# A change to a kernel

A Trainium2 kernel in Tile for eight cores. Each change is traced through the code before it is run; then its result is given, and at the end why.

## The inputs

From the reference program:

~~~python
D_MODEL = 1024
BATCH = 1
SEQ = 512
DEPTH = 2
GRID_W = 64
CTX_LEN = 256
EPS = 1e-6
N_Q_HEADS = 8
N_KV_HEADS = 2
HEAD_DIM = 64
Q_PER_KV = N_Q_HEADS // N_KV_HEADS
ATTN_WIDTH = N_Q_HEADS * HEAD_DIM
KV_WIDTH = N_KV_HEADS * HEAD_DIM
Q_BLOCK = 128
ROPE_THETA = 10000.0
POOL_WINDOWS = (2, 4, 8, 16)
POOL_GROUP = 128
POOL_WIDTH = POOL_GROUP * len(POOL_WINDOWS)
SG_GROUPS = 4
SG_GROUP_WIDTH = 128
SG_CHUNK = 128
SG_WIDTH = SG_GROUPS * SG_GROUP_WIDTH
CONV_WIDTH = 512
CONV_K = 3
EVEN_IN = ATTN_WIDTH + 2 * KV_WIDTH + POOL_WIDTH
ODD_IN = 2 * SG_WIDTH + 3 * CONV_WIDTH
MIX_WIDTH = ATTN_WIDTH + POOL_WIDTH
N_GROUPS = 4
EXPERTS_PER_GROUP = 4
N_EXPERTS = N_GROUPS * EXPERTS_PER_GROUP
TOP_K = 2
D_EXPERT = 256
kernel_name = 'hybrid_diffusion_attn_pool_sgmlp_conv_hmoe'
~~~

The reference program's inputs, by name, type and shape, before any split over the cores:

~~~text
x: bfloat16 [1, 512, 1024]
c: bfloat16 [1, 1024]
ctx: bfloat16 [1, 256, 1024]
c_ctx: bfloat16 [1024]
mod_w: bfloat16 [2, 1024, 6144]
mod_b: bfloat16 [2, 6144]
norm1_g: bfloat16 [2, 1024]
norm2_g: bfloat16 [2, 1024]
even_w_in: bfloat16 [1, 1024, 1280]
q_gain: bfloat16 [1, 64]
k_gain: bfloat16 [1, 64]
pool_w: bfloat16 [1, 4, 128, 128]
pool_scale: bfloat16 [1, 512]
even_w_out: bfloat16 [1, 1024, 1024]
odd_w_in: bfloat16 [1, 1024, 2560]
sg_gain: bfloat16 [1, 4, 128]
sg_w: bfloat16 [1, 4, 128, 128]
sg_b: bfloat16 [1, 4, 128]
conv_w: bfloat16 [1, 3, 1, 512]
odd_w_out: bfloat16 [1, 1024, 1024]
router_g_w: bfloat16 [2, 1024, 4]
router_g_b: bfloat16 [2, 4]
router_e_w: bfloat16 [2, 1024, 16]
router_e_b: bfloat16 [2, 16]
w_gate: bfloat16 [2, 16, 1024, 256]
w_up: bfloat16 [2, 16, 1024, 256]
w_down: bfloat16 [2, 16, 256, 1024]
~~~

## The kernel

This version passes the check below. Parts that the changes do not touch are left out, as marked.

~~~python
import numpy as np
import ml_dtypes
import concourse.bass as bass
from concourse import mybir
from concourse.kernels.custom_comms import mesh
AF = mybir.ActivationFunctionType
ALU = mybir.AluOpType
AX = mybir.AxisListType
BF = mybir.dt.bfloat16
F32 = mybir.dt.float32
G = [list(range(8))]
EPS = 1e-6
LNEXP = "natural_log_exp_and_others"
# ... lines 14 to 22 left out
def _consts():
    ident = np.eye(128)
    bd = np.kron(np.eye(2), np.full((64, 64), 1.0 / 64))
# ... lines 26 to 35 left out
    ones = np.ones((128, 128))
    cb = np.concatenate([ident, bd, rot, ones_d, e, ones], axis=1).astype(ml_dtypes.bfloat16)
# ... lines 38 to 47 left out
    for r in range(8):
        tok = 64 * r - 8 + np.arange(80)
        pool[r, :80] = (tok >= 0) & (tok < 512)
        for g, w in enumerate((2, 4, 8, 16)):
            t = 64 * r + np.arange(64)
            lo = np.clip(t - w // 2, 0, 512)
            hi = np.clip(t + w - w // 2, 0, 512)
# ... lines 55 to 60 left out
def kernel(tc, ins, outs):
    nc = tc.nc
    V, S, P, T, SY = nc.vector, nc.scalar, nc.gpsimd, nc.tensor, nc.sync
# ... lines 64 to 70 left out
    def sb(name, bufs=1):
        cm = tc.sbuf_pool(name=name, bufs=bufs)
        return cm
    with sb("main") as mp, nc.allow_low_precision("bf16 intermediates"), nc.allow_non_contiguous_dma("small tables"):
        S.preload_act_table_set(LNEXP)
        pid = SY.partition_id()
        pidA = S.partition_id()
        pidP = P.partition_id()
        pidV = V.partition_id()
        def tile(shape, dt, name, bufs=None):
            if name[:2] in ("e0", "e1"):
                name = "e" + name[2:]
            return mp.tile(shape, dt, name=name, tag=name, **({} if bufs is None else {"bufs": bufs}))
# ... lines 84 to 88 left out
        RING = 13
        gates = {}
        pending_gate = []
        def gate(name):
            pending_gate.append(name)
        def open_gate(name, inst):
            for i in gates.get(name, ()):
                tc.add_manual_dep(i, inst.ins.name, mybir.DependencyInfo(mybir.DependencyClass.Sync, mybir.DependencyReason.DATA), reason="weights behind an exchange")
        def wload(out_ap, in_ap):
            i = SY.dma_start(out=out_ap, in_=in_ap).ins
            if len(chain) >= DEPTH:
                tc.add_manual_dep(i, chain[-DEPTH].name, mybir.DependencyInfo(mybir.DependencyClass.Sync, mybir.DependencyReason.DATA), reason="bounded DMA queue")
            chain.append(i)
            while pending_gate:
                gates.setdefault(pending_gate.pop(), []).append(i)
        def wload_k(out_t, in_ap, n=2):
            src = in_ap.rearrange("(k p) n -> p k n", p=128)
            for k in range(0, 8, n):
                wload(out_t[:, k : k + n, :], src[:, k : k + n, :])
        def wslot(name, k=8):
            return mp.tile([128, k, 4096 // k], BF, name=name, tag="wring", bufs=RING)
# ... lines 110 to 117 stand in the diff
        cb = tile([128, 768], BF, "cb")
        SY.dma_start(out=cb[:], in_=cb_d[:, :])
        ident, bd, rotm, ones_d, emat, ones = (cb[:, 128 * i : 128 * (i + 1)] for i in range(6))
        mwA = mp.tile([128, 8, 256], BF, name="mwA", tag="e_hT")
        wload_k(mwA, ins["mod_w"][0, :, bass.ds(pid * 256, 256)], 4)
        vt2 = tile([96, 128], BF, "vt2")
        SY.dma_start(out=vt2[:], in_=ins["mod_b"].rearrange("l (k p) -> (l k) p", p=128))
        vt3 = tile([54, 128], BF, "vt3")
        SY.dma_start(out=vt3[0:16, :], in_=ins["norm1_g"].rearrange("l (k p) -> (l k) p", p=128))
        SY.dma_start(out=vt3[16:32, :], in_=ins["norm2_g"].rearrange("l (k p) -> (l k) p", p=128))
        for i, nm in ((0, "q_gain"), (1, "k_gain")):
            SY.dma_start(out=vt3[32 + i : 33 + i, :].rearrange("a (h d) -> a h d", h=2), in_=ins[nm][0:1, :].unsqueeze(1).to_broadcast([1, 2, 64]))
        SY.dma_start(out=vt3[34:38, :], in_=ins["pool_scale"].rearrange("l (k p) -> (l k) p", p=128))
        SY.dma_start(out=vt3[38:50, :], in_=ins["conv_w"][0, :, 0, :].rearrange("w (k p) -> (w k) p", p=128))
        wi = ins["even_w_in"][0]
# ... lines 133 to 135 left out
        SY.dma_start(out=rope[:], in_=rope_d[bass.ds(pid, 1), :, :].rearrange("a p n -> (a p) n"))
        wq = wslot("wq")
        wload_k(wq, wi[:, 0:512])
# ... lines 139 to 141 left out
        SY.dma_start(out=ptab[:], in_=pool_d[bass.ds(pid, 1), :].to_broadcast([128, 336]))
        poolw = tile([128, 4, 128], BF, "poolw")
        SY.dma_start(out=poolw[:], in_=ins["pool_w"][0].rearrange("g c d -> c g d"))
        gate("kv")
        mwB = wslot("mwB")
        wload_k(mwB, ins["mod_w"][0, :, bass.ds(pid * 512 + 2048, 512)])
        wo0p, wo0a = wslot("wo0p", 4), wslot("wo0a", 4)
        wo = ins["even_w_out"][0]
        for j in range(4):
            wload(wo0p[:, j, :], wo[512 + 128 * j : 640 + 128 * j, :])
        for hf in range(2):
            wload(wo0a[64 * hf : 64 * hf + 64, :, :], wo[256 * hf : 256 * hf + 256, :].rearrange("(k p) n -> p k n", p=64))
        wo0 = [wo0a[:, i, :] for i in range(4)] + [wo0p[:, i, :] for i in range(4)]
# ... lines 155 to 165 left out
        def load_moe(l):
# ... lines 167 to 173 left out
            for e in range(2):
                for m in range(2):
                    wload(d[:, 2 * e + m, :], ins["w_down"][l, e, 128 * m : 128 * m + 128, :])
            wg.append(g[:].rearrange("p (e k) n -> p e k n", e=2))
            wu.append(u[:].rearrange("p (e k) n -> p e k n", e=2))
            wd.append(d[:].rearrange("p (e m) n -> p e m n", e=2))
        load_moe(0)
        mwL = []
        for hf in range(2):
            t_ = mp.tile([128, 8, 384], BF, name=f"mwL{hf}", tag="wring", bufs=RING)
            wload_k(t_, ins["mod_w"][1, :, bass.ds(pid * 768 + 384 * hf, 384)], 4)
            mwL.append(t_)
        sgw = tile([64, 4, 128], BF, "sgw")
        SY.dma_start(out=sgw[:], in_=ins["sg_w"][0, :, bass.ds((pid % 2) * 64, 64), :].rearrange("g p q -> p g q"))
        sgb = tile([1, 4, 64], BF, "sgb")
        SY.dma_start(out=sgb[:], in_=ins["sg_b"][0:1, :, bass.ds((pid % 2) * 64, 64)])
        sgg = tile([64, 512], BF, "sgg")
        SY.dma_start(out=sgg[:], in_=ins["sg_gain"][0:1].rearrange("a g c -> a (g c)").to_broadcast([64, 512]))
        w1 = ins["odd_w_in"][0]
        wi1 = {}
        for lo in (512, 1024, 2048, 0, 1536):
            wi1[lo] = wslot(f"wi1_{lo}")
            if lo == 0:
                for q in range(4):
                    gate(f"a2a0{q}")
                    wload(wi1[lo][:, 2 * q : 2 * q + 2, :], w1[256 * q : 256 * q + 256, lo : lo + 512].rearrange("(k p) n -> p k n", p=128))
            else:
                wload_k(wi1[lo], w1[:, lo : lo + 512])
        wo1 = []
        for hf in range(2):
            t_ = wslot(f"wo1_{hf}", 4)
# ... lines 205 to 210 stand in the diff
        V.memset(epst[:], EPS)
        mxz = tile([128, 4, 64], BF, "mxz")
        P.memset(mxz[:], 0.0)
        zr = tile([128, 10, 4, 2], F32, "zr")
        P.memset(zr[:], 0.0)
        z = tile([128, 4, 66], F32, "z")
        P.memset(z[:], 0.0)
        vs = tile([128, 6, 2, 65], BF, "vs")
        P.memset(vs[:], 1.0)
        kvall = tile([128, 2, 8, 96], BF, "kvall")
        mAr = tile([128, 8, 4], F32, "mAr")
        rcv = {"B": tile([128, 8, 4], F32, "rcvB"), "L": tile([128, 8, 6], F32, "rcvL")}
        cc_open = []
        def cc_begin(outs_, n):
            if cc_open:
                cc_open.pop().__exit__(None, None, None)
            cm = tc.collective(replica_groups=G, shared_outs=outs_, sems=n)
            cc = cm.__enter__()
            cc_open.append(cm)
            return cc, list(cc.sems)
        def xch(ccs, out_ap, in_ap, pattern="R P f -> S P R f", a2a=False):
            cc, free = ccs
            sem = free.pop(0)
            kw = {"rearrange" if a2a else "repeat": pattern}
            inc = cc.remote_dma_broadcast_einops(out_ap, in_ap, remote_sem=sem, **kw)
            cc.wait_inc(sem, inc, acquire=[out_ap])
        ccA = cc_begin([mAr[:], kvall[:], rcv["B"][:]], 3)
        pp = tc.psum_pool(name="ps", bufs=1)
        pspool = pp.__enter__()
        def bank(tag, shape, dt, name):
# ... lines 241 to 246 stand in the diff
        def bt(ap, n=8):
            return ap.unsqueeze(2).to_broadcast([128, n, 64])
        xT = tile([128, 8, 64], F32, "xT")
        mix0 = tile([128, 8, 64], BF, "mix0")
        mod1 = tile([128, 2, 16], F32, "mod1")
        mB = tile([128, 32], F32, "mB")
# ... lines 253 to 259 stand in the diff
        ce = tile([128, 16], F32, "ce")
        S.activation(out=ce[:], in_=ct[:], func=AF.Exp, scale=-1.0)
        V.tensor_scalar_add(out=ce[:], in0=ce[:], scalar1=1.0)
        V.reciprocal(out=ce[:], in_=ce[:])
        sc = tile([128, 16], BF, "sc")
        V.tensor_mul(out=sc[:], in0=ct[:], in1=ce[:])
        scv = sc[:].rearrange("p (v k) -> p k v", v=2)
        xn = mp.tile([112, 1024], BF, name="xn", tag="e_yr1")
        ss = tile([112, 1], F32, "ss")
        S.activation(out=xn[:], in_=xr[:], func=AF.Square, scale=1.0 / 32.0, accum_out=ss[:])
# ... lines 270 to 311 stand in the diff
            for k in range(8):
                T.matmul(ps[:, 0:32], lhsT=wkv[:, k, c0 : c0 + 128], rhs=aC[:, k, :], start=False, stop=k == 7, skip_group_check=True)
        kg, qg = vc[:, 33:34], vc[:, 32:33]
        k_sq = tile([128, 96], BF, "k_sq")
# ... lines 316 to 322 stand in the diff
        k_l1 = tile([128, 96], F32, "k_l1")
        rsqrt(k_l1[:], prk[:, 0, 0:96], k_l0[:])
        t1 = tile([128, 64], F32, "k_t1")
        t2 = tile([128, 64], F32, "k_t2")
        V.scalar_tensor_tensor(out=t1[:], in0=psk[:, 32:96], scalar=kg, in1=cos, op0=ALU.mult, op1=ALU.mult)
        V.tensor_mul(out=t2[:], in0=prk[:, 1, 0:64], in1=sin)
        V.tensor_add(out=t1[:], in0=t1[:], in1=t2[:])
        S.copy(out=kvT[:, 1, :], in_=psvv[:])
# ... lines 331 to 361 stand in the diff
                T.matmul(psp[:, g, 64:80], lhsT=wp[:, k, 128 * g : 128 * g + 128], rhs=aH[:, k, :], start=False, stop=k == 7, skip_group_check=True)
# ... lines 363 to 369 stand in the diff
        s2 = tile([128, 4, 80], F32, "s2")
        s4 = tile([128, 3, 80], F32, "s4")
        s8 = tile([128, 2, 80], F32, "s8")
        s16 = tile([128, 1, 80], F32, "s16")
        P.tensor_add(out=s2[:, :, 1:79], in0=pm[:, :, 0:78], in1=pm[:, :, 1:79])
        P.tensor_add(out=s4[:, :, 2:78], in0=s2[:, 1:4, 1:77], in1=s2[:, 1:4, 3:79])
        P.tensor_add(out=s8[:, :, 4:76], in0=s4[:, 1:3, 2:74], in1=s4[:, 1:3, 6:78])
        P.tensor_add(out=s16[:, :, 8:72], in0=s8[:, 1:2, 4:68], in1=s8[:, 1:2, 12:76])
        dd = tile([128, 4, 64], F32, "dd")
        db = tile([128, 4, 64], BF, "db")
# ... lines 380 to 443 stand in the diff
            for j, (t_, c0_) in enumerate(w):
                for k in range(8):
                    T.matmul(ps[:, j : j + 1], lhsT=t_[:, k, c0_ : c0_ + 128], rhs=sc[:, k : k + 1], start=k == 0, stop=k == 7)
            snd = tile([128, n], F32, "snd" + key)
            V.tensor_copy(out=snd[:], in_=ps[:])
# ... lines 449 to 461 stand in the diff
                for i, m in enumerate(ms):
                    T.matmul(ps[:, k, :], lhsT=w[m][:, 128 * k : 128 * k + 128], rhs=mix[:, m, :], start=k + i == 0, stop=False, skip_group_check=True)
            return ps
        def proj_rest(ps, w, mix, ms, h, g, name):
            tmp = tile([128, 8, 64], F32, "o_tmp")
            hn = tile([128, 8, 64], F32, name)
            for hf in range(2):
                c = slice(4 * hf, 4 * hf + 4)
                for k in range(4 * hf, 4 * hf + 4):
                    for i, m in enumerate(ms):
                        T.matmul(ps[:, k, :], lhsT=w[m][:, 128 * k : 128 * k + 128], rhs=mix[:, m, :], start=False, stop=i == len(ms) - 1, skip_group_check=True)
            for hf in range(2):
                c = slice(4 * hf, 4 * hf + 4)
                V.tensor_mul(out=tmp[:, c], in0=ps[:, c], in1=bt(g[:, c], 4))
                V.tensor_add(out=hn[:, c], in0=tmp[:, c], in1=h[:, c])
            return hn
        class Norm:
            def __init__(self, A, B, tag):
                self.A, self.B = A, B
                self.sq = tile([128, 8, 64], BF, "n_sq")
                self.hA = tile([128, 8, 64], F32, "n_hA")
                self.ps = bank(tag, [128, 64], F32, "n_ps")
            def stats(self, h, lo, hi):
                S.activation(out=self.sq[:, lo:hi], in_=h[:, lo:hi], func=AF.Square)
                for k in range(lo, hi):
                    T.matmul(self.ps[:], lhsT=ones_d, rhs=self.sq[:, k, :], start=k == 0, stop=k == 7)
            def scale(self, h, lo, hi):
                V.tensor_mul(out=self.hA[:, lo:hi], in0=h[:, lo:hi], in1=bt(self.A[:, lo:hi], hi - lo))
            def finish(self, sent=None):
                l0 = tile([128, 64], F32, "n_l0")
                l1 = tile([128, 64], F32, "n_l1")
                rsqrt(l1[:], self.ps[:], l0[:])
                t = tile([128, 8, 64], BF, "n_t")
                for hf in range(2):
                    c = slice(4 * hf, 4 * hf + 4)
                    V.tensor_mul(out=self.hA[:, c], in0=self.hA[:, c], in1=l1[:].unsqueeze(1).to_broadcast([128, 4, 64]))
                    self.last = V.tensor_add(out=t[:, c], in0=self.hA[:, c], in1=bt(self.B[:, c], 4))
                    if sent is not None:
                        sent(hf, t)
                return t
        def moe_buffers(l):
# ... lines 503 to 529 stand in the diff
            V.memset(ep[:], -1e30)
            V.tensor_copy(out=gp[:, 0:4], in_=pl[:, 0:4])
            g8 = tile([64, 8], F32, "e_g8")
# ... lines 533 to 537 left out
            S.activation(out=ge[:], in_=gp[:, 0:4], func=AF.Exp, bias=gm[:], accum_out=gs[:])
# ... lines 539 to 541 left out
            V.tensor_mul(out=em[:], in0=pl[:, 4:20].rearrange("p (g e) -> p g e", g=4), in1=goh[:].unsqueeze(2).to_broadcast([64, 4, 4]))
            V.tensor_reduce(out=ep[:, 0:4], in_=em[:].rearrange("p g e -> p e g"), axis=AX.X, op=ALU.add)
# ... lines 544 to 548 left out
            S.activation(out=ee[:], in_=ep[:, 0:4], func=AF.Exp, bias=nme[:])
            S.preload_act_table_set(SILU)
            we = tile([64, 4], F32, "e_we")
            ws = tile([64, 1], F32, "e_ws")
            V.scalar_tensor_tensor(out=we[:], in0=ep[:, 0:4], scalar=e8[:, 1:2], in1=ee[:], op0=ALU.is_ge, op1=ALU.mult, accum_out=ws[:])
            V.tensor_mul(out=ws[:], in0=ws[:], in1=gs[:])
            V.reciprocal(out=ws[:], in_=ws[:])
# ... lines 556 to 568 stand in the diff
                sg = tile([128, 512], BF, "e_sg", bufs=2)
# ... lines 570 to 575 stand in the diff
            gu(0, 1, 1)
            act(0, 1)
            gu(1, 0, 0)
            gu(1, 0, 1)
            bcast(1)
            act(1, 0)
# ... lines 582 to 606 stand in the diff
            down(0, (0, 1, 2))
            down(0, (3,))
            send(0)
            down(1, (0, 1, 2, 3))
            send(1)
            down(2, (0, 1, 2, 3))
            send(2)
# ... lines 614 to 628 stand in the diff
        h2 = tile([128, 8, 64], F32, "h2")
        nrm2 = []
        def piece0(q, pq):
            if q == 0:
                mod_add(mL, 48, "L")
                for c0, v0 in ((8, 8), (32, 24)):
                    V.scalar_tensor_tensor(out=mL[:, c0 : c0 + 8], in0=mL[:, c0 : c0 + 8], scalar=1.0, in1=vc[:, v0 : v0 + 8], op0=ALU.add, op1=ALU.mult)
                nrm2.append(Norm(mL[:, 8:16], mL[:, 0:8], "W"))
            for i in range(2):
# ... lines 638 to 656 stand in the diff
            for j in range(4):
# ... lines 658 to 668 stand in the diff
            c = slice(128 * g, 128 * g + 128)
            S.activation(out=vsq[:, c], in_=pv[:, c], func=AF.Square, scale=128.0 ** -0.5, accum_out=vms[:, g : g + 1])
        pvg = tile([64, 512], F32, "pvg")
        V.tensor_mul(out=pvg[:], in0=pv[:], in1=sgg[:])
        vl0 = tile([64, 4], F32, "vl0")
        vl1 = tile([64, 4], F32, "vl1")
        rsqrt(vl1[:], vms[:], vl0[:])
        hx = tile([128, 4, 64], F32, "hx")
        S.copy(out=hx[:], in_=phx)
# ... lines 678 to 684 stand in the diff
        V.tensor_copy(out=ze[:, :, 0:1], in_=z[:, :, 1:2])
        V.tensor_copy(out=ze[:, :, 1:2], in_=z[:, :, 64:65])
        xch(c2, zr[:, 1:9].rearrange("p r a b -> p r (a b)"), ze[:].rearrange("p a b -> p (a b)"))
# ... lines 688 to 743 stand in the diff
~~~

## The check

Each version is built for the chip and then run in the instruction-level simulator with its race detector on. The run must end, and the outputs must be finite and agree with the reference within bounds. A version can fail by a data race, a semaphore race, a deadlock, NaN or inf, wrong values, a read of memory that it has not written, or a refusal by the build. The simulator fills memory that was never written with NaN and refuses most reads of bytes that still belong to an earlier tile. Tile gives a tile its slot at its first write; tiles of one tag take their slots in the order in which the code first writes them, while other ready work may be reordered; a deadlock over slots is found when the kernel is built.

## Change 1, to the kernel above

~~~diff
--- before.py
+++ after.py
@@ -110,8 +110,8 @@
         xr = mp.tile([112, 1024], BF, name="xr", tag="e_yr0")
         S.dma_start(out=xr[0:64, :], in_=ins["x"][0, bass.ds(pidA * 64, 64), :])
         S.dma_start(out=xr[64:96, :], in_=ins["ctx"][0])
-        S.dma_start(out=xr[96:104, :], in_=ins["x"][0, bass.ds(((pidA + 1) % 8) * 64, 8), :])
-        S.dma_start(out=xr[104:112, :], in_=ins["x"][0, bass.ds(((pidA + 7) % 8) * 64 + 56, 8), :])
+        P.dma_start(out=xr[96:104, :], in_=ins["x"][0, bass.ds(((pidP + 1) % 8) * 64, 8), :])
+        P.dma_start(out=xr[104:112, :], in_=ins["x"][0, bass.ds(((pidP + 7) % 8) * 64 + 56, 8), :])
         vt1 = tile([16, 128], BF, "vt1")
         SY.dma_start(out=vt1[0:8, :], in_=ins["c"][0].rearrange("(k p) -> k p", p=128))
         SY.dma_start(out=vt1[8:16, :], in_=ins["c_ctx"][:].rearrange("(k p) -> k p", p=128))
@@ -205,6 +205,7 @@
             for j in range(4):
                 wload(t_[:, j, :], ins["odd_w_out"][0, 512 * hf + 128 * j : 512 * hf + 128 * j + 128, :])
                 wo1.append(t_[:, j, :])
+        gate("vn")
         load_router(1)
         load_moe(1)
         epst = tile([128, 1], F32, "epst")
@@ -241,6 +242,10 @@
             return pspool.tile(shape, dt, name=name, tag=tag)
         def pair(tag, name):
             return pspool.tile([128, 2, 512], F32, name=name, tag=tag)
+        def warm(n):
+            wt = bank("W", [128, 512], F32, "warm")
+            for _ in range(n):
+                T.matmul(wt[:], lhsT=ident, rhs=cb[:, 0:512], start=True, stop=True)
         def rsqrt(out_ap, in_ap, tmp_ap):
             S.activation(out=tmp_ap, in_=in_ap, func=AF.Ln, bias=epst[0 : in_ap.shape[0], :])
             S.activation(out=out_ap, in_=tmp_ap, func=AF.Exp, scale=-0.5)
@@ -253,7 +258,7 @@
         mL = tile([128, 48], F32, "mL")
         vb = tile([128, 96], F32, "vb")
         vc = tile([128, 50], F32, "vc")
-        pst = bank("s0", [128, 16], BF, "pst")
+        pst = bank("s2", [128, 16], BF, "pst")
         T.transpose(pst[:], vt1[:], ident[0:16, 0:16])
         ct = tile([128, 16], F32, "ct")
         V.tensor_copy(out=ct[:], in_=pst[:])
@@ -270,42 +275,52 @@
         rs0 = tile([112, 1], F32, "rs0")
         rs = tile([112, 1], F32, "rs")
         rsqrt(rs[:], ss[:], rs0[:])
-        V.tensor_scalar_mul(out=xn[:], in0=xr[:], scalar1=rs[:])
-        psm = bank("s1", [128, 2, 2], F32, "psm")
+        psv2 = bank("d0", [128, 96], BF, "psv2")
+        psv3 = bank("d1", [128, 50], BF, "psv3")
+        psm = bank("s2", [128, 2, 2], F32, "psm")
         for j in range(2):
             for k in range(8):
                 T.matmul(psm[:, j, :], lhsT=mwA[:, k, 128 * j : 128 * j + 128], rhs=scv[:, k, :], start=k == 0, stop=k == 7)
         mAs = tile([128, 4], F32, "mAs")
         V.tensor_copy(out=mAs[:], in_=psm[:].rearrange("p a b -> p (a b)"))
         xch(ccA, mAr[:], mAs[:])
-        pxn = bank("s2", [128, 8, 112], BF, "pxn")
-        for k in range(8):
-            T.transpose(pxn[:, k, :], xn[:, 128 * k : 128 * k + 128], ident[0:112, 0:112])
-        psv2 = bank("s0", [128, 96], BF, "psv2")
         T.transpose(psv2[:], vt2[:], ident[0:96, 0:96])
         V.tensor_copy(out=vb[:], in_=psv2[:])
-        psv3 = bank("s1", [128, 50], BF, "psv3")
         T.transpose(psv3[:], vt3[0:50, :], ident[0:50, 0:50])
         V.tensor_copy(out=vc[:], in_=psv3[:])
+        V.tensor_scalar_mul(out=xn[:], in0=xr[:], scalar1=rs[:])
+        pxo = bank("d2", [128, 8, 64], BF, "pxo")
+        pxc = bank("s2", [128, 8, 32], BF, "pxc")
+        pxh = bank("W", [128, 8, 16], BF, "pxh")
+        for k in range(8):
+            T.transpose(pxo[:, k, :], xn[0:64, 128 * k : 128 * k + 128], ident[0:64, 0:64])
+        for k in range(8):
+            T.transpose(pxc[:, k, :], xn[64:96, 128 * k : 128 * k + 128], ident[64:96, 64:96])
+        for k in range(8):
+            T.transpose(pxh[:, k, :], xn[96:112, 128 * k : 128 * k + 128], ident[96:112, 96:112])
         V.tensor_add(out=mod1[:], in0=mAr[:].rearrange("p r (t v) -> p v (r t)", v=2), in1=vb[:, 0:16].unsqueeze(1).to_broadcast([128, 2, 16]))
         V.scalar_tensor_tensor(out=mod1[:, :, 8:16], in0=mod1[:, :, 8:16], scalar=1.0, in1=vc[:, 0:8].unsqueeze(1).to_broadcast([128, 2, 8]), op0=ALU.add, op1=ALU.mult)
         aO = tile([128, 8, 64], BF, "aO")
         aC = tile([128, 8, 32], BF, "aC")
         aH = tile([128, 8, 16], BF, "aH")
-        def modulate(eng, dst, k, lo, hi, v):
-            if eng is S:
-                S.activation(out=dst[:, k, :], in_=pxn[:, k, lo:hi], func=AF.Identity, scale=mod1[:, v, 8 + k : 9 + k], bias=mod1[:, v, k : k + 1])
-            else:
-                V.tensor_scalar(out=dst[:, k, :], in0=pxn[:, k, lo:hi], scalar1=mod1[:, v, 8 + k : 9 + k], scalar2=mod1[:, v, k : k + 1], op0=ALU.mult, op1=ALU.add)
-        for k in range(8):
-            modulate(V, aO, k, 0, 64, 0)
-            modulate(S, aC, k, 64, 96, 1)
+        aO32 = tile([128, 8, 64], F32, "aO32")
+        for lo in (0, 4):
+            c = slice(lo, lo + 4)
+            V.tensor_mul(out=aO32[:, c], in0=pxo[:, c], in1=bt(mod1[:, 0, 8 + lo : 12 + lo], 4))
+            V.tensor_add(out=aO[:, c], in0=aO32[:, c], in1=bt(mod1[:, 0, lo : lo + 4], 4))
+        aH32 = tile([128, 8, 16], F32, "aH32")
+        V.tensor_mul(out=aH32[:], in0=pxh[:], in1=mod1[:, 0, 8:16].unsqueeze(2).to_broadcast([128, 8, 16]))
+        V.tensor_add(out=aH[:], in0=aH32[:], in1=mod1[:, 0, 0:8].unsqueeze(2).to_broadcast([128, 8, 16]))
+        def modulate(dst, lo, hi, v):
+            for k in range(8):
+                S.activation(out=dst[:, k, :], in_=pxc[:, k, lo:hi], func=AF.Identity, scale=mod1[:, v, 8 + k : 9 + k], bias=mod1[:, v, k : k + 1])
+        modulate(aC, 0, 32, 1)
         kvT = tile([128, 2, 96], BF, "kvT")
         qT = tile([128, 4, 64], BF, "qT")
         pm = tile([128, 4, 80], F32, "pm")
         cos, sin = rope[:, 0:64], rope[:, 64:128]
-        psk = bank("s0", [128, 96], F32, "psk")
-        psvv = bank("s1", [128, 96], F32, "psvv")
+        psk = bank("d0", [128, 96], F32, "psk")
+        psvv = bank("d1", [128, 96], F32, "psvv")
         for ps, c0 in ((psk, 0), (psvv, 128)):
             for k in range(8):
                 T.matmul(ps[:, 32:96], lhsT=wkv[:, k, c0 : c0 + 128], rhs=aO[:, k, :], start=k == 0, stop=k == 7, skip_group_check=True)
@@ -316,7 +331,7 @@
         S.activation(out=k_sq[:], in_=psk[:], func=AF.Square)
         gk = tile([128, 64], BF, "gk")
         V.tensor_scalar_mul(out=gk[:], in0=psk[:, 32:96], scalar1=kg)
-        prk = pair("d0", "prk")
+        prk = pair("d2", "prk")
         T.matmul(prk[:, 0, 0:96], lhsT=bd, rhs=k_sq[:], start=True, stop=True)
         T.matmul(prk[:, 1, 0:64], lhsT=rotm, rhs=gk[:], start=True, stop=True)
         k_l0 = tile([128, 96], F32, "k_l0")
@@ -331,31 +346,76 @@
         V.scalar_tensor_tensor(out=kvT[:, 0, 0:32], in0=psk[:, 0:32], scalar=kg, in1=k_l1[:, 0:32], op0=ALU.mult, op1=ALU.mult)
         open_gate("kv", V.tensor_mul(out=kvT[:, 0, 32:96], in0=t1[:], in1=k_l1[:, 32:96]))
         xch(ccA, kvall[:], kvT[:], "R P a f -> S P a R f")
-        psq = bank("s2", [128, 4, 64], F32, "psq")
-        for j in range(4):
-            for k in range(8):
-                for h in range(2):
-                    c0 = 256 * h + 64 * j
-                    T.matmul(psq[64 * h : 64 * h + 64, j, :], lhsT=wq[:, k, c0 : c0 + 64], rhs=aO[:, k, :], start=k == 0, stop=k == 7)
-        for k in range(8):
-            modulate(S, aH, k, 96, 112, 0)
+        psq = [bank(tg, [128, 2, 64], F32, "psq") for tg in ("W", "s2")]
         q_sq = tile([128, 4, 64], BF, "q_sq")
-        S.activation(out=q_sq[:], in_=psq[:], func=AF.Square)
         gq = tile([128, 4, 64], BF, "gq")
-        V.tensor_scalar_mul(out=gq[:], in0=psq[:], scalar1=qg)
-        prq = pair("d1", "prq")
-        T.matmul(prq[:, 0, 0:256], lhsT=bd, rhs=q_sq[:].rearrange("p a b -> p (a b)"), start=True, stop=True)
-        T.matmul(prq[:, 1, 0:256], lhsT=rotm, rhs=gq[:].rearrange("p a b -> p (a b)"), start=True, stop=True)
         q_l0 = tile([128, 256], F32, "q_l0")
         q_l1 = tile([128, 256], F32, "q_l1")
-        rsqrt(q_l1[:], prq[:, 0, 0:256], q_l0[:])
         q1 = tile([128, 4, 64], F32, "q_t1")
         q2 = tile([128, 4, 64], F32, "q_t2")
-        V.scalar_tensor_tensor(out=q1[:], in0=psq[:], scalar=qg, in1=cos.unsqueeze(1).to_broadcast([128, 4, 64]), op0=ALU.mult, op1=ALU.mult)
-        V.tensor_mul(out=q2[:], in0=prq[:, 1, 0:256].rearrange("p (a b) -> p a b", a=4), in1=sin.unsqueeze(1).to_broadcast([128, 4, 64]))
-        V.tensor_add(out=q1[:], in0=q1[:], in1=q2[:])
-        V.tensor_mul(out=qT[:].rearrange("p a b -> p (a b)"), in0=q1[:].rearrange("p a b -> p (a b)"), in1=q_l1[:])
-        psp = bank("s0", [128, 4, 80], F32, "psp")
+        fl = lambda ap: ap.rearrange("p a b -> p (a b)")
+        prq = []
+        for hq in range(2):
+            for j in range(2):
+                for k in range(8):
+                    for h in range(2):
+                        c0 = 256 * h + 64 * (2 * hq + j)
+                        T.matmul(psq[hq][64 * h : 64 * h + 64, j, :], lhsT=wq[:, k, c0 : c0 + 64], rhs=aO[:, k, :], start=k == 0, stop=k == 7)
+        for hq in range(2):
+            c = slice(2 * hq, 2 * hq + 2)
+            f = slice(128 * hq, 128 * hq + 128)
+            S.activation(out=q_sq[:, c], in_=psq[hq][:], func=AF.Square)
+            V.tensor_scalar_mul(out=gq[:, c], in0=psq[hq][:], scalar1=qg)
+            V.scalar_tensor_tensor(out=q1[:, c], in0=psq[hq][:], scalar=qg, in1=cos.unsqueeze(1).to_broadcast([128, 2, 64]), op0=ALU.mult, op1=ALU.mult)
+            pr = pair(f"d{hq}", "prq")
+            T.matmul(pr[:, 0, 0:128], lhsT=bd, rhs=fl(q_sq[:, c]), start=True, stop=True)
+            T.matmul(pr[:, 1, 0:128], lhsT=rotm, rhs=fl(gq[:, c]), start=True, stop=True)
+            rsqrt(q_l1[:, f], pr[:, 0, 0:128], q_l0[:, f])
+            V.tensor_mul(out=q2[:, c], in0=pr[:, 1, 0:128].rearrange("p (a b) -> p a b", a=2), in1=sin.unsqueeze(1).to_broadcast([128, 2, 64]))
+            V.tensor_add(out=q1[:, c], in0=q1[:, c], in1=q2[:, c])
+            V.tensor_mul(out=fl(qT[:, c]), in0=fl(q1[:, c]), in1=q_l1[:, f])
+        nm = tile([128, 2, 128], BF, "nm")
+        pT = tile([128, 4, 768], BF, "pT")
+        on = tile([128, 2, 2, 64], BF, "on")
+        kflat = kvall[:, 0].rearrange("p r t -> p (r t)")
+        vflat = kvall[:, 1].rearrange("p r t -> p (r t)")
+        qflat = qT[:].rearrange("p a b -> p (a b)")
+        stt = {}
+        def blk(b):
+            half, kv = b // 2, b % 2
+            return half, slice(64 * kv, 64 * kv + 64), slice(128 * half, 128 * half + 128)
+        def at_S(b):
+            half, rows, q_ = blk(b)
+            pss = pair(f"d{b % 3}", "pss")
+            T.matmul(pss[:, 0, :], lhsT=qflat[rows, q_], rhs=kflat[rows, 0:512], start=True, stop=True)
+            T.matmul(pss[:, 1, 0:256], lhsT=qflat[rows, q_], rhs=kflat[rows, 512:768], start=True, stop=True)
+            V.tensor_reduce(out=mxz[:, b, 0:1], in_=fl(pss[:])[:, 0:768], axis=AX.X, op=ALU.max, negate=True)
+            stt[b] = pss
+        def at_M(b):
+            half, rows, q_ = blk(b)
+            mx = stt[b][rows, 1, 384:512]
+            T.matmul(mx, lhsT=mxz[:, b, :], rhs=ident, start=True, stop=True)
+            S.copy(out=nm[rows, half, :], in_=mx)
+        def at_T(b):
+            half, rows, q_ = blk(b)
+            pT_ = fl(stt[b][:])
+            for t in range(6):
+                T.matmul(pT_[:, 128 * t : 128 * t + 128], lhsT=kflat[rows, 128 * t : 128 * t + 128], rhs=qflat[rows, q_], start=t % 4 == 0, stop=False, skip_group_check=True)
+            for lo, n in ((0, 4), (512, 2)):
+                T.matmul(pT_[:, lo : lo + 128 * n].rearrange("p (n q) -> p n q", n=n), lhsT=emat[rows, :], rhs=nm[rows, half : half + 1, :].to_broadcast([64, n, 128]), start=False, stop=True, skip_group_check=True)
+            S.activation(out=pT[:, b, :], in_=pT_[:, 0:768], func=AF.Exp, scale=0.125)
+        def at_V(b, po):
+            half, rows, q_ = blk(b)
+            for t in range(6):
+                T.matmul(po[:, half, b % 2, :], lhsT=pT[:, b, 128 * t : 128 * t + 128], rhs=vs[:, t, b % 2, :], start=t == 0, stop=t == 5)
+        def at_N(half, po):
+            rc = tile([128, 2, 1], F32, f"rc{half}")
+            V.reciprocal(out=rc[:], in_=po[:, half, :, 64:65])
+            V.tensor_mul(out=on[:, half], in0=po[:, half, :, 0:64], in1=rc[:].to_broadcast([128, 2, 64]))
+            pot_ = bank("W", [128, 128], BF, "pot_")
+            T.transpose(pot_[:], on[:, half].rearrange("p v d -> p (v d)"), ident)
+            V.tensor_copy(out=mix0[:, 2 * half : 2 * half + 2, :], in_=pot_[:].rearrange("p (a b) -> p a b", a=2))
+        psp = bank("W", [128, 4, 80], F32, "psp")
         for g in range(4):
             for k in range(8):
                 T.matmul(psp[:, g, 0:64], lhsT=wp[:, k, 128 * g : 128 * g + 128], rhs=aO[:, k, :], start=g + k == 0, stop=k == 7, skip_group_check=True)
@@ -363,7 +423,7 @@
         mask = ptab[:, 0:80]
         V.tensor_mul(out=pm[:, :, 8:80], in0=psp[:, :, 0:72], in1=mask[:, 8:80].unsqueeze(1).to_broadcast([128, 4, 72]))
         V.tensor_mul(out=pm[:, :, 0:8], in0=psp[:, :, 72:80], in1=mask[:, 0:8].unsqueeze(1).to_broadcast([128, 4, 8]))
-        pxr = bank("s1", [128, 8, 64], BF, "pxr")
+        pxr = bank("s2", [128, 8, 64], BF, "pxr")
         for k in range(8):
             T.transpose(pxr[:, k, :], xr[0:64, 128 * k : 128 * k + 128], ident[0:64, 0:64])
         S.copy(out=xT[:], in_=pxr[:])
@@ -380,64 +440,26 @@
         for g, s_ in enumerate((s2, s4, s8, s16)):
             P.tensor_mul(out=dd[:, g, :], in0=s_[:, 0, 8:72], in1=ptab[:, 80 + 64 * g : 144 + 64 * g])
         P.tensor_sub(out=db[:], in0=dd[:], in1=pm[:, :, 8:72])
-        nm = tile([128, 2, 128], BF, "nm")
-        pT = tile([128, 4, 768], BF, "pT")
-        on = tile([128, 2, 2, 64], BF, "on")
-        kflat = kvall[:, 0].rearrange("p r t -> p (r t)")
-        vflat = kvall[:, 1].rearrange("p r t -> p (r t)")
-        qflat = qT[:].rearrange("p a b -> p (a b)")
-        stt = {}
-        def blk(b):
-            half, kv = b // 2, b % 2
-            return half, slice(64 * kv, 64 * kv + 64), slice(128 * half, 128 * half + 128)
-        def at_S(b):
-            half, rows, q_ = blk(b)
-            pss = pair(f"d{b % 2}", "pss")
-            T.matmul(pss[:, 0, :], lhsT=qflat[rows, q_], rhs=kflat[rows, 0:512], start=True, stop=True)
-            T.matmul(pss[:, 1, 0:256], lhsT=qflat[rows, q_], rhs=kflat[rows, 512:768], start=True, stop=True)
-            V.tensor_reduce(out=mxz[:, b, 0:1], in_=pss[:].rearrange("p a b -> p (a b)")[:, 0:768], axis=AX.X, op=ALU.max, negate=True)
-            stt[b] = pss
-        def at_T(b):
-            half, rows, q_ = blk(b)
-            pa, pb_ = bank("s0", [128, 4, 128], F32, "psTa"), bank("s1", [128, 2, 128], F32, "psTb")
-            for t in range(6):
-                o = pa[:, t, :] if t < 4 else pb_[:, t - 4, :]
-                T.matmul(o, lhsT=kflat[rows, 128 * t : 128 * t + 128], rhs=qflat[rows, q_], start=t % 4 == 0, stop=False, skip_group_check=True)
-            mx = stt[b][rows, 1, 384:512]
-            T.matmul(mx, lhsT=mxz[:, b, :], rhs=ident, start=True, stop=True)
-            S.copy(out=nm[rows, half, :], in_=mx)
-            for o, n in ((pa, 4), (pb_, 2)):
-                T.matmul(o[:], lhsT=emat[rows, :], rhs=nm[rows, half : half + 1, :].to_broadcast([64, n, 128]), start=False, stop=True, skip_group_check=True)
-            S.activation(out=pT[:, b, 0:512], in_=pa[:].rearrange("p a b -> p (a b)"), func=AF.Exp, scale=0.125)
-            S.activation(out=pT[:, b, 512:768], in_=pb_[:].rearrange("p a b -> p (a b)"), func=AF.Exp, scale=0.125)
-        def at_V(b, po):
-            half, rows, q_ = blk(b)
-            for t in range(6):
-                T.matmul(po[:, half, b % 2, :], lhsT=pT[:, b, 128 * t : 128 * t + 128], rhs=vs[:, t, b % 2, :], start=t == 0, stop=t == 5)
-        def at_N(half, po):
-            rc = tile([128, 2, 1], F32, f"rc{half}")
-            V.reciprocal(out=rc[:], in_=po[:, half, :, 64:65])
-            V.tensor_mul(out=on[:, half], in0=po[:, half, :, 0:64], in1=rc[:].to_broadcast([128, 2, 64]))
-            pot_ = bank("W", [128, 128], BF, "pot_")
-            T.transpose(pot_[:], on[:, half].rearrange("p v d -> p (v d)"), ident)
-            V.tensor_copy(out=mix0[:, 2 * half : 2 * half + 2, :], in_=pot_[:].rearrange("p (a b) -> p a b", a=2))
         at_S(0)
         at_S(1)
+        at_S(2)
         psvt = bank("W", [128, 6, 128], BF, "psvt")
         for t in range(6):
             T.transpose(psvt[:, t, :], vflat[:, 128 * t : 128 * t + 128], ident)
         S.copy(out=vs[:, :, :, 0:64], in_=psvt[:].rearrange("p t (v d) -> p t v d", v=2))
+        at_M(0)
+        at_M(1)
+        at_T(0)
         po = bank("s2", [128, 2, 2, 65], F32, "po")
-        at_T(0)
-        at_S(2)
         at_T(1)
+        at_M(2)
         at_V(0, po)
         at_S(3)
         at_T(2)
         at_V(1, po)
+        at_M(3)
+        at_N(0, po)
         at_T(3)
-        at_V(2, po)
-        at_N(0, po)
         def mod_piece(w, dst, boff, key, ccs, tag):
             n = len(w)
             ps = bank(tag, [128, n], F32, "psmo" + key)
@@ -449,13 +471,12 @@
             xch(ccs, rcv[key][:], snd[:])
         def mod_add(dst, boff, key):
             V.tensor_add(out=dst[:], in0=rcv[key][:].rearrange("p r f -> p (r f)"), in1=vb[:, boff : boff + dst.shape[1]])
-        ppl = pair("d0", "ppl")
+        at_V(2, po)
+        ppl = pair("d1", "ppl")
         for g in range(4):
             T.matmul(ppl[:, 0, 64 * g : 64 * g + 64], lhsT=poolw[:, g, :], rhs=db[:, g, :], start=True, stop=True)
         V.tensor_mul(out=mix0[:, 4:8, :], in0=ppl[:, 0, 0:256].rearrange("p (a b) -> p a b", a=4), in1=vc[:, 34:38].unsqueeze(2).to_broadcast([128, 4, 64]))
-        mod_piece([(mwB, 128 * j) for j in range(4)], mB, 16, "B", ccA, "s0")
-        at_V(3, po)
-        at_N(1, po)
+        mod_piece([(mwB, 128 * j) for j in range(4)], mB, 16, "B", ccA, "W")
         def proj_first(w, mix, ms, tag, name):
             ps = bank(tag, [128, 8, 64], F32, name)
             for k in range(8):
@@ -503,27 +524,27 @@
             tall = tile([128, 2, 8, 4, 64], BF, "e_tall")
             cT = tile([16, 8, 64], BF, "e_cT")
             yr = [tile([128, 8, 2, 64], BF, f"e_yr{q}") for q in range(4)]
-            ccs = cc_begin([tall[:].rearrange("p a r k t -> p (a r k t)"), cT[:]] + [y[:] for y in yr] + ([rcv["L"][:]] if l == 0 else []), 8 if l == 0 else 7)
-            return tall, cT, yr, ccs
-        def moe(l, h, nrm, buf, piece):
-            tall, cT, yr, ccs = buf
+            oas = [] if l == 0 else [mp.tile([64, 8, 512], BF, name=f"oa{hf}", tag="wring", bufs=RING) for hf in range(2)]
+            ccs = cc_begin([o[:] for o in oas] + [tall[:].rearrange("p a r k t -> p (a r k t)"), cT[:]] + [y[:] for y in yr] + ([rcv["L"][:]] if l == 0 else []), 8 if l == 0 else 11)
+            return tall, cT, yr, ccs, oas
+        def moe(l, h, nrm, buf, piece, after):
+            tall, cT, yr, ccs, oas = buf
             cb2 = tile([128, 2, 512], BF, "e_cb2")
             hT = tile([128, 2, 2, 512], BF, "e_hT")
             t = nrm.finish(lambda hf, t_: xch(ccs, tall[:, hf].rearrange("p r k t -> p r (k t)"), t_[:, 4 * hf : 4 * hf + 4, :].rearrange("p k t -> p (k t)")))
             open_gate(f"t{l}", nrm.last)
-            pl = bank("s2", [64, 20], F32, "pl")
+            pl = bank("W", [64, 20], F32, "pl")
             for k in range(8):
                 T.matmul(pl[:], lhsT=t[:, k, :], rhs=rw[:, l, k, :], start=k == 0, stop=False)
             T.matmul(pl[:], lhsT=ones[0:1, 0:64], rhs=rb[:, l, :], start=False, stop=True)
             pgu = {}
             def gu(e, m, hf):
                 if hf == 0:
-                    pgu[e, m] = pair(f"d{m}", "pgu")
+                    pgu[e, m] = pair(f"d{(2 * e + m) % 3}", "pgu")
                 for i, w in enumerate((wg, wu)):
                     for k in range(4 * hf, 4 * hf + 4):
                         T.matmul(pgu[e, m][:, i, :], lhsT=w[l][:, e, k, 128 * m : 128 * m + 128], rhs=tall[:, hf, :, k % 4, :], start=k == 0, stop=k == 7)
             gu(0, 0, 0)
-            gu(0, 1, 0)
             gp = tile([64, 8], F32, "e_gp")
             ep = tile([64, 8], F32, "e_ep")
             V.memset(gp[:], -1e30)
@@ -556,13 +577,13 @@
             V.tensor_scalar_mul(out=we[:], in0=we[:], scalar1=ws[:])
             comb = tile([64, 4, 4], BF, "e_comb")
             V.tensor_mul(out=comb[:], in0=goh[:].unsqueeze(2).to_broadcast([64, 4, 4]), in1=we[:].unsqueeze(1).to_broadcast([64, 4, 4]))
-            pct = bank("s1", [16, 64], BF, "pct")
+            pct = bank("W", [16, 64], BF, "pct")
             T.transpose(pct[:], comb[:].rearrange("p g e -> p (g e)"), ident[0:64, 0:64])
             cTs = tile([16, 64], BF, "e_cTs")
             V.tensor_copy(out=cTs[:], in_=pct[:])
             xch(ccs, cT[:], cTs[:])
             def bcast(e):
-                pcb = bank("s0", [128, 512], F32, "pcb")
+                pcb = bank("s2", [128, 512], F32, "pcb")
                 T.matmul(pcb[:], lhsT=sel[:, e, :], rhs=cT[:].rearrange("p r t -> p (r t)"), start=True, stop=True)
                 S.copy(out=cb2[:, e, :], in_=pcb[:])
             def act(e, m):
@@ -570,6 +591,7 @@
                 S.activation(out=sg[:], in_=pgu[e, m][:, 0, :], func=AF.Silu)
                 V.tensor_mul(out=sg[:], in0=sg[:], in1=cb2[:, e, :])
                 V.tensor_mul(out=hT[:, e, m, :], in0=pgu[e, m][:, 1, :], in1=sg[:])
+            gu(0, 1, 0)
             gu(0, 0, 1)
             bcast(0)
             act(0, 0)
@@ -582,25 +604,25 @@
             gu(1, 1, 0)
             gu(1, 1, 1)
             act(1, 1)
-            S.preload_act_table_set(LNEXP)
             if l == 0:
+                S.preload_act_table_set(LNEXP)
                 mod_piece([(mwL[j // 3], 128 * (j % 3)) for j in range(6)], mL, 48, "L", ccs, "s2")
             pyt = {}
             def down(q, parts):
                 if 0 in parts:
-                    pyt[q] = pair(f"d{q % 2}", "py")
+                    pyt[q] = pair(f"d{(q + 1) % 3}", "py")
                 for i in range(2):
                     k = 2 * q + i
                     for p_ in parts:
                         T.matmul(pyt[q][:, i, :], lhsT=wd[l][:, p_ // 2, p_ % 2, 128 * k : 128 * k + 128], rhs=hT[:, p_ // 2, p_ % 2, :], start=p_ == 0, stop=p_ == 3)
             def send(q):
                 ys = tile([128, 8, 2, 64], BF, "e_ys", bufs=2)
-                S.copy(out=ys[:, :, 0, :], in_=pyt[q][:, 0, :].rearrange("p (s t) -> p s t", s=8))
-                yi = V.tensor_copy(out=ys[:, :, 1, :], in_=pyt[q][:, 1, :].rearrange("p (s t) -> p s t", s=8))
+                o, i_ = ys[:].rearrange("p s k t -> p k s t"), pyt[q][:].rearrange("p k (s t) -> p k s t", s=8)
+                yi = S.copy(out=o, in_=i_) if q % 3 == 0 else V.tensor_copy(out=o, in_=i_)
                 open_gate(f"a2a{l}{q}", yi)
                 xch(ccs, yr[q][:].rearrange("p r k t -> p r (k t)"), ys[:].rearrange("p r k t -> p r (k t)"), "R P S F -> S P R F", a2a=True)
             def recv(q):
-                pq = bank(f"s{q % 2}", [128, 2, 64], F32, "pq")
+                pq = bank("s2", [128, 2, 64], F32, "pq")
                 for r in range(8):
                     T.matmul(pq[:].rearrange("p k t -> p (k t)"), lhsT=ident, rhs=yr[q][:, r].rearrange("p k t -> p (k t)"), start=r == 0, stop=r == 7)
                 piece(q, pq)
@@ -614,15 +636,18 @@
             recv(0)
             down(3, (0, 1, 2, 3))
             send(3)
-            recv(1)
-            recv(2)
-            recv(3)
-        ps = proj_first(wo0, mix0, (4, 5, 6, 7), "s0", "o0")
+            for q in range(4):
+                if q:
+                    recv(q)
+                after(q)
+        ps = proj_first(wo0, mix0, (4, 5, 6, 7), "d2", "o0")
+        at_V(3, po)
+        at_N(1, po)
         mod_add(mB, 16, "B")
         V.scalar_tensor_tensor(out=mB[:, 16:24], in0=mB[:, 16:24], scalar=1.0, in1=vc[:, 16:24], op0=ALU.add, op1=ALU.mult)
         h1 = proj_rest(ps, wo0, mix0, (0, 1, 2, 3), xT, mB[:, 0:8], "h1")
         buf = moe_buffers(0)
-        nrm = Norm(mB[:, 16:24], mB[:, 8:16], "s1")
+        nrm = Norm(mB[:, 16:24], mB[:, 8:16], "s2")
         nrm.stats(h1, 0, 4)
         nrm.stats(h1, 4, 8)
         nrm.scale(h1, 0, 8)
@@ -638,19 +663,20 @@
                 k = 2 * q + i
                 V.scalar_tensor_tensor(out=h2[:, k, :], in0=pq[:, i, :], scalar=mB[:, 24 + k : 25 + k], in1=h1[:, k, :], op0=ALU.mult, op1=ALU.add)
             nrm2[0].scale(h2, 2 * q, 2 * q + 2)
+        def after0(q):
             nrm2[0].stats(h2, 2 * q, 2 * q + 2)
-        moe(0, h1, nrm, buf, piece0)
+        moe(0, h1, nrm, buf, piece0, after0)
         vnr = mp.tile([64, 8, 512], BF, name="vnr", tag="e_tall")
         c2 = cc_begin([vnr[:], zr[:]], 2)
         mix1 = tile([128, 8, 64], BF, "mix1")
-        psg = bank("s2", [64, 2, 4, 64], BF, "psg")
+        psg = bank("d0", [64, 2, 4, 64], BF, "psg")
         sgT = tile([64, 2, 4, 64], BF, "sgT")
         for s_ in range(2):
             for g in range(4):
                 T.transpose(psg[:, s_, g, :], sgw[:, g, 64 * s_ : 64 * s_ + 64], ident[0:64, 0:64])
         a = nrm2[0].finish()
         V.tensor_copy(out=sgT[:], in_=psg[:])
-        pv = bank("s0", [64, 512], F32, "pv")
+        pv = bank("d2", [64, 512], F32, "pv")
         for k in range(8):
             T.matmul(pv[:], lhsT=a[:, k, :], rhs=wi1[512][:, k, :], start=k == 0, stop=k == 7)
         def proj4(off, out_ap):
@@ -658,11 +684,13 @@
                 for k in range(8):
                     T.matmul(out_ap[:, 64 * j : 64 * j + 64], lhsT=wi1[off][:, k, 128 * j : 128 * j + 128], rhs=a[:, k, :], start=k == 0, stop=k == 7)
             return out_ap.rearrange("p (a b) -> p a b", a=4)
-        phc, pub = pair("d0", "phc"), pair("d1", "pub")
+        phc, pub = pair("d1", "phc"), pair("d0", "pub")
         phx = proj4(1024, phc[:, 0, 0:256])
         pcg = proj4(2048, phc[:, 1, 0:256])
         pbg = proj4(1536, pub[:, 0, 0:256])
         pu = proj4(0, pub[:, 1, 0:256])
+        pss = bank("s2", [128, 4, 64], F32, "psS")
+        T.matmul(pss[:], lhsT=ones[0:1, :], rhs=sgb[:], start=True, stop=False, skip_group_check=True)
         vsq = tile([64, 512], BF, "vsq")
         vms = tile([64, 4], F32, "vms")
         for g in range(4):
@@ -678,7 +706,8 @@
         vn = tile([64, 512], BF, "vn")
         for g in range(4):
             c = slice(128 * g, 128 * g + 128)
-            V.tensor_scalar_mul(out=vn[:, c], in0=pvg[:, c], scalar1=vl1[:, g : g + 1])
+            vi = V.tensor_scalar_mul(out=vn[:, c], in0=pvg[:, c], scalar1=vl1[:, g : g + 1])
+        open_gate("vn", vi)
         xch(c2, vnr[:], vn[:])
         V.tensor_mul(out=z[:, :, 1:65], in0=pcg, in1=hx[:])
         ze = tile([128, 4, 2], F32, "ze")
@@ -688,56 +717,49 @@
         cw = [vc[:, 38 + 4 * w : 42 + 4 * w] for w in range(3)]
         zc = tile([128, 4, 64], F32, "zc")
         zt = tile([128, 4, 64], F32, "zt")
-        P.tensor_mul(out=zc[:], in0=z[:, :, 1:65], in1=bt(cw[1], 4))
-        P.tensor_mul(out=zt[:], in0=z[:, :, 0:64], in1=bt(cw[0], 4))
-        P.tensor_add(out=zc[:], in0=zc[:], in1=zt[:])
-        P.tensor_mul(out=zt[:], in0=z[:, :, 2:66], in1=bt(cw[2], 4))
-        P.tensor_add(out=zc[:], in0=zc[:], in1=zt[:])
+        V.tensor_mul(out=zc[:], in0=z[:, :, 1:65], in1=bt(cw[1], 4))
+        V.tensor_mul(out=zt[:], in0=z[:, :, 0:64], in1=bt(cw[0], 4))
+        V.tensor_add(out=zc[:], in0=zc[:], in1=zt[:])
+        V.tensor_mul(out=zt[:], in0=z[:, :, 2:66], in1=bt(cw[2], 4))
+        V.tensor_add(out=zc[:], in0=zc[:], in1=zt[:])
         u = tile([128, 4, 64], F32, "u")
         S.copy(out=u[:], in_=pu)
+        vp = mp.tile([64, 2, 512], BF, name="vp", tag="e_yr3")
+        V.tensor_copy(out=vp[:], in_=vnr[:, bass.ds((pidV // 2) * 2, 2), :])
         zh = tile([128, 4, 2], F32, "zh")
         V.tensor_mul(out=zh[:, :, 0:1], in0=zr[:, bass.ds(pidV, 1), :, 1:2].rearrange("p a k b -> p (a k) b"), in1=cw[0].unsqueeze(2))
         V.tensor_mul(out=zh[:, :, 1:2], in0=zr[:, bass.ds(pidV + 2, 1), :, 0:1].rearrange("p a k b -> p (a k) b"), in1=cw[2].unsqueeze(2))
-        vp = mp.tile([64, 2, 512], BF, name="vp", tag="e_yr3")
-        V.tensor_copy(out=vp[:], in_=vnr[:, bass.ds((pidV // 2) * 2, 2), :])
         V.tensor_add(out=zc[:, :, 0:1], in0=zc[:, :, 0:1], in1=zh[:, :, 0:1])
         V.tensor_add(out=zc[:, :, 63:64], in0=zc[:, :, 63:64], in1=zh[:, :, 1:2])
         V.tensor_mul(out=mix1[:, 4:8, :], in0=pbg, in1=zc[:])
-        pss = bank("s1", [128, 4, 64], F32, "psS")
         for g in range(4):
             for s_ in range(2):
-                T.matmul(pss[:, g, :], lhsT=vp[:, s_, 128 * g : 128 * g + 128], rhs=sgT[:, s_, g, :], start=s_ == 0, stop=False)
-            T.matmul(pss[:, g, :], lhsT=ones[0:1, :], rhs=sgb[:, g, :], start=False, stop=True)
+                T.matmul(pss[:, g, :], lhsT=vp[:, s_, 128 * g : 128 * g + 128], rhs=sgT[:, s_, g, :], start=False, stop=s_ == 1, skip_group_check=True)
         V.tensor_mul(out=mix1[:, 0:4, :], in0=pss[:], in1=u[:])
-        ps = proj_first(wo1, mix1, (4, 5, 6, 7), "s0", "o1")
+        ps = proj_first(wo1, mix1, (4, 5, 6, 7), "d2", "o1")
         h3 = proj_rest(ps, wo1, mix1, (0, 1, 2, 3), h2, mL[:, 16:24], "h3")
         buf = moe_buffers(1)
         nrm = Norm(mL[:, 32:40], mL[:, 24:32], "W")
         nrm.stats(h3, 0, 4)
         nrm.stats(h3, 4, 8)
         nrm.scale(h3, 0, 8)
-        fin = []
+        hbs = {}
         def piece1(q, pq):
-            if q == 0:
-                fin.append(1)
-            hb = tile([128, 2, 64], BF, "hb", bufs=2)
+            hbs[q] = tile([128, 2, 64], BF, "hb", bufs=2)
             for i in range(2):
                 k = 2 * q + i
-                V.scalar_tensor_tensor(out=hb[:, i, :], in0=pq[:, i, :], scalar=mL[:, 40 + k : 41 + k], in1=h3[:, k, :], op0=ALU.mult, op1=ALU.add)
-            pot = bank("s2" if q % 2 else "W", [64, 2, 128], BF, "pot")
+                V.scalar_tensor_tensor(out=hbs[q][:, i, :], in0=pq[:, i, :], scalar=mL[:, 40 + k : 41 + k], in1=h3[:, k, :], op0=ALU.mult, op1=ALU.add)
+        def after1(q):
+            ccs, oas = buf[3], buf[4]
+            pot = bank("W", [64, 2, 128], BF, "pot")
             for i in range(2):
-                T.transpose(pot[:, i, :], hb[:, i, :], ident)
+                T.transpose(pot[:, i, :], hbs[q][:, i, :], ident)
             ot = tile([64, 256], BF, f"ot{q}")
             S.copy(out=ot[:], in_=pot[:].rearrange("p a b -> p (a b)"))
-            ots.append(ot)
-        ots = []
-        moe(1, h3, nrm, buf, piece1)
-        oas = [mp.tile([64, 8, 512], BF, name=f"oa{hf}", tag="wring", bufs=RING) for hf in range(2)]
-        c4 = cc_begin([o[:] for o in oas], 4)
-        for q in range(4):
             oa = oas[q // 2][:, :, 256 * (q % 2) : 256 * (q % 2) + 256]
-            xch(c4, oa, ots[q][:])
+            xch(ccs, oa, ot[:])
             SY.dma_start(out=out[0].rearrange("(r p) d -> p r d", r=8)[:, :, 256 * q : 256 * q + 256], in_=oa)
+        moe(1, h3, nrm, buf, piece1, after1)
         cc_open.pop().__exit__(None, None, None)
         pp.__exit__(None, None, None)
         sp_order.__exit__(None, None, None)
~~~

### Trace

1. Hunks in the diff's order.
- `xr` rows 96 to 111: two loads move from the ACT queue to the Pool queue, with `pidP`.
- `gate("vn")` before `load_router(1)`; `warm` defined.
- Prologue: `pst` and `psm` on s2, `psv2` d0, `psv3` d1, `pxn` split into `pxo` d2, `pxc` s2, `pxh` W; new `aO32`, `aH32`.
- K on d0/d1/d2; Q in two halves; attention transposes its scores inside the score pair; `at_M` new.
- MoE: `oas` join the layer-1 collective, sems 8 or 11; pairs rotate over d0, d1, d2; `send` is one copy; `after` is new.
- Odd layer: `psS` opened early with the bias; convolution on V; `vp` moved up; `open_gate("vn", vi)`.
- Tail: output exchange in `after1`, `c4` gone.

2. PSUM space. Printed tags after the change are d0, d1, d2 (two banks each, from `pair`), s2 and W. 2+2+2+1+1 = 8 banks, the whole PSUM. No printed s0 or s1 use survives: `psTa`, `psTb`, `pcb`, `pv`, `pct`, `psS`, `o0`, `o1`, `pq` all moved. Fits.

3. Are slots handed on without a cycle?
- d0: `psv2`, `psk`, `prq0`, `pss0`, `pss3`, then gu(0,0), gu(1,1), py2. `at_S(3)` needs `pss0` finished; its last reader, the Exp in `at_T(0)`, stands before it.
- d1: `psv3`, `psvv`, `prq1`, `pss1`, `ppl`, gu(0,1), py0, py3. `at_T(1)` precedes `ppl`; `send(0)` precedes `down(3)`.
- d2: `pxo`, `prk`, `pss2`, `o0`, gu(1,0), py1. `at_T(2)` precedes `proj_first`.
- gu(1,1) is (2+1)%3 = 0, after `act(0, 0)`; py1 is d2, after `act(1, 0)`.
- s2: `pst`, `psm`, `pxc`, `psq[1]`, `pxr`, `po`, the norm, `pcb`, `psmoL`, `pq`. `po` lives until `at_N(1, po)`, which stands before `nrm.stats`.
- W: `pxh`, `psq[0]`, `psp`, `psvt`, `pot_`, `psmoB`, `pot_`, `pl`, `pct`, then `nrm2`, first written in `after0(0)`.
- Odd layer: `psg` d0 is copied to `sgT` before `pub` is written; `pv` d2 is read by `vsq` and `pvg` before `o1`; `psS` follows the last `pq`.
Every old tile has its last accessor before the next tile's first write.

4. Transposes by row group. `xn[64:96]` with `ident[64:96, 64:96]` has K=32 at partition 64; `xn[96:112]` with `ident[96:112, 96:112]` has K=16 at 96. Are those starts legal? The Trainium skill's TensorE page allows row positions 0/32/64/96, so 96 with at most 32 rows fits. The PSUM page warns that different row tiles may not write one bank together: `pxo`, `pxc`, `pxh` lie in three different tags, hence three banks. Output runs are 64, 32 and 16 bf16 elements, unit step and even, so the pairwise transpose writes land straight.
The identity blocks are diagonal, so each yields the plain transpose. `bt(mod1[:, 0, 8 + lo : 12 + lo], 4)` is [128,4,64], matching `pxo[:, c]` for lo=0 and lo=4. One PSUM operand per V instruction. `aH` uses v=0 and `aC` v=1, as in the old code.

5. Pool loads. `pidP` is defined with the others. Rows 96..103 and 104..111 are disjoint, bf16 to bf16 with no cast, and `xr` is read by the Square through Tile's tracking. For core 7, (7+1)%8*64 = 0; for core 0, (0+7)%8*64+56 = 504, within 512. Closed.

6. Q halves. hq=0: c0 = 256h+64j covers j=0,1; hq=1 covers 128 and 192. `psq[hq][64h:64h+64, j, :]` interleaves h in different quadrants; j=1 starts only after j=0 has stopped, and first_mm keeps the data. `pr[:, 0, 0:128]` and `q_l1[:, f]` are both 128 wide; `fl(qT[:, c])` is 2×64 = 128. Closed.

7. Attention in one pair. Block 0: scores fill bank 0 (0:512) and bank 1 (0:256); the reduce reads 768 columns. `at_M` writes bank 1, columns 384:512, start=True on 64 partitions; this clears bits, not data, and the scores are already reduced because `mxz` feeds it. `S.copy` takes `nm`. Then `at_T`: t=0 starts bank 0, t=1..3 overwrite where bits are clear; t=4 (4%4==0) starts bank 1 at column 512, t=5 overwrites 640:768. The `emat` matmuls add to 0:512 and 512:768. Does t=4 hit the pending read of `mx`? Same tile and bank on two engines, which Tile serialises. Exp reads 0:768, all written. Last block 3 sits on d0 with rows 64:128 and `nm[rows, 1]`, distinct from the other three. `at_M(3)` follows `at_S(3)`. Matmuls of one block use one row group; `at_M` is full height, with a copy between it and the bank-1 matmuls.

8. `po` groups: 0, 1, 2, 3 each run t=0..5 whole, so a later start breaks no open sum; `at_N(0)` reads before `at_V(2)` writes, serialised by bank.

9. Gate "vn". It attaches to the first `wload` after it. Whether `load_router` uses `wload` is left out. Could the load wait for something that waits for it? `vi` needs `pv`, `sgg`, `wi1[512]`, the last two loaded ahead of the gate on SP. If the router load takes it, `rw[:, 1]` is disjoint in the free dimension from the `rw[:, 0]` that `moe(0)` reads, so access tracking by region makes no cycle. Behind it on SP come only layer-1 weights and output stores in the printed code. The `mAr` exchange cannot be ordered behind the gated "kv" load: that load already waits for `kvT`, which needs the `mAr` exchange written far later. `vi` is bound by the g loop before `open_gate`. No cycle visible.

10. Collective for layer 1. Sems: 2 (tall halves) + 1 (cT) + 4 (yr) + 4 (oa) = 11; layer 0: 2+1+4+1 = 8. Both lists end empty. `oas` are in `shared_outs`, so peers' slots are covered before any write. Ring order: `oas` come after `d1` in the ring of 13. If `d1` is gated on "t1" (left out), that needs `nrm.last`, a V add which depends on `h3` and `mL`, not on the collective, so no circle. The older ring tiles, layer-0 weights, are finished by then. Each `oa` quarter is read by its own store after its exchange.

11. MoE pieces. `ys` viewed as k,s,t and `pyt` as k,s,t are both [128,2,8,64]; ACT and V may read PSUM. `yi` is set either way, so the a2a gates still open. `after(0)` runs after `recv(0)`; q=1..3 call `recv` first. `nrm2` stats run k=0..7 over four calls, and W takes no other tile meanwhile. In layer 1 `hb` has two slots and `after1(q)` consumes each before q+2. Skipping LNEXP for l=1 is harmless: only copies follow Silu there, and the skill's ScalarE page has copy in every set.

12. `psS`: `ones[0:1, :]` against `sgb[:]` writes all [128,4,64] with start; then eight matmuls accumulate with bits set. Same sum, no other writer of s2 in between. The convolution on V keeps its order: `z` and `ze` are written and sent before V waits at `vp` and `zh`. `warm` has no printed call.

13. Space: `aO32` 2048 B and `aH32` 512 B of new SBUF; the total cannot be formed from the printed lines, and `oas` were already in the ring.

14. Weighing: no fault follows from the printed lines. The riskiest new access is the in-place transposed score tile, closed by `start=t % 4 == 0` clearing each bank after the reduce and the `nm` copy. Residual doubts are the partition-96 transposes under the builder and the unseen router load behind "vn". The forecast is a pass.

Verdict before the run: it passes the check (chance of passing: 77 in 100).

### Result

The version passed the check.

## Why change 1 passed

A near version deadlocked:

~~~text
concourse.bass_interp.DeadlockException: Deadlock detected!
Tile psq_418 (needed by I-457, InstMatmult from kernel.py::357) is waiting for a slot of tag 's2' of pool 'ps' (bufs=1); all of that tag's slots are held by pxc_324.
If the tiles on a line above must be live at the same time, raise bufs= for their tag or give some of them another tag.
Core 0, ins I-181, InstDMACopy from kernel.py::98 deadlocked waiting for instruction I-870, InstTensorTensor from kernel.py::514 to complete in instruction I-181
Core 0, ins I-182, InstDMACopy from kernel.py::98 deadlocked waiting for instruction I-181, InstDMACopy from kernel.py::98 to start in instruction I-182
[cut]
~~~

From that version to this one:

~~~diff
--- before.py
+++ after.py
@@ -291,9 +291,12 @@
         V.tensor_scalar_mul(out=xn[:], in0=xr[:], scalar1=rs[:])
         pxo = bank("d2", [128, 8, 64], BF, "pxo")
-        pxc = bank("s2", [128, 8, 48], BF, "pxc")
+        pxc = bank("s2", [128, 8, 32], BF, "pxc")
+        pxh = bank("W", [128, 8, 16], BF, "pxh")
         for k in range(8):
             T.transpose(pxo[:, k, :], xn[0:64, 128 * k : 128 * k + 128], ident[0:64, 0:64])
         for k in range(8):
-            T.transpose(pxc[:, k, :], xn[64:112, 128 * k : 128 * k + 128], ident[64:112, 64:112])
+            T.transpose(pxc[:, k, :], xn[64:96, 128 * k : 128 * k + 128], ident[64:96, 64:96])
+        for k in range(8):
+            T.transpose(pxh[:, k, :], xn[96:112, 128 * k : 128 * k + 128], ident[96:112, 96:112])
         V.tensor_add(out=mod1[:], in0=mAr[:].rearrange("p r (t v) -> p v (r t)", v=2), in1=vb[:, 0:16].unsqueeze(1).to_broadcast([128, 2, 16]))
         V.scalar_tensor_tensor(out=mod1[:, :, 8:16], in0=mod1[:, :, 8:16], scalar=1.0, in1=vc[:, 0:8].unsqueeze(1).to_broadcast([128, 2, 8]), op0=ALU.add, op1=ALU.mult)
@@ -306,4 +309,7 @@
             V.tensor_mul(out=aO32[:, c], in0=pxo[:, c], in1=bt(mod1[:, 0, 8 + lo : 12 + lo], 4))
             V.tensor_add(out=aO[:, c], in0=aO32[:, c], in1=bt(mod1[:, 0, lo : lo + 4], 4))
+        aH32 = tile([128, 8, 16], F32, "aH32")
+        V.tensor_mul(out=aH32[:], in0=pxh[:], in1=mod1[:, 0, 8:16].unsqueeze(2).to_broadcast([128, 8, 16]))
+        V.tensor_add(out=aH[:], in0=aH32[:], in1=mod1[:, 0, 0:8].unsqueeze(2).to_broadcast([128, 8, 16]))
         def modulate(dst, lo, hi, v):
             for k in range(8):
@@ -369,5 +375,4 @@
             V.tensor_add(out=q1[:, c], in0=q1[:, c], in1=q2[:, c])
             V.tensor_mul(out=fl(qT[:, c]), in0=fl(q1[:, c]), in1=q_l1[:, f])
-        modulate(aH, 32, 48, 0)
         nm = tile([128, 2, 128], BF, "nm")
         pT = tile([128, 4, 768], BF, "pT")
~~~

The place most easily broken is the hand-over of bank s2 in the prologue. `psq` takes it through `for tg in ("W", "s2")`, and `bufs=1` leaves one slot, so no reader of `pxc` may stand behind work that needs the new tile.

In the near version `pxc` held context and halo together, and `modulate(aH, 32, 48, 0)` read it after the whole Q block. The message names that: `psq_418` waits for s2, held by `pxc_324`. The Q matmul needs the slot. The late halo read keeps it, and that read, on the scalar engine, likely sits behind the Q activations that need `psq`. Only the slot pair is printed; that inner leg is not. The kernel before change 1 fits it: there `pxn` and `psq` also share s2, and the halo read stands after the Q matmuls but ahead of `S.activation(out=q_sq[:], in_=psq[:], func=AF.Square)`, and that kernel passes.

Here the halo has its own bank, `pxh = bank("W", [128, 8, 16], BF, "pxh")`. Its only reader, `V.tensor_mul(out=aH32[:], in0=pxh[:], ...)`, and the last reader of `pxc`, `modulate(aC, 0, 32, 1)`, both precede `psq`. So W and s2 are each free in turn. The rule, one slot per tag held until the tile's last accessor, comes from the message and the builder.

The message's weight-load lines, I-181 waiting for I-870, look like followers of the stall.

The trace in hindsight. The forecast was right. Step 3 decided it, by listing s2 and W in order and asking that each old tile's last accessor precede the next first write. It quoted no reader for `pxc` or `pxh`; those are `modulate(aC, 0, 32, 1)` and the `aH32` multiply.

Recounted: eight banks, 8 and 11 semaphores, the `pT_` starts at t=0 and t=4 hold.

Steps 9 and 10 rested on left-out lines, `load_router` and the gate on "t1". The pass settles that neither closes a cycle when built, and that the partition-96 transposes and the unformed space total are accepted. The simulator's pass does not settle how the transposes behave on a chip: not run.

To carry over. When a PSUM tag with bufs=1 is given to a new tile, find the old tile's last reader and check that it stands before the new tile's first write, or at least ahead of everything on its engine that needs the new tile, above all when one tile bundles data with early and late readers.
